# A change to a kernel

A Trainium2 kernel in Tile for eight cores. Each change is traced through the code before it is run; then its result is given, and at the end why.

## The inputs

From the reference program:

~~~python
D_MODEL = 1024
BATCH = 1
SEQ = 256
DEPTH = 2
HEAD_DIM = 64
EPS = 1e-6
WIN_Q_HEADS = 6
WIN_KV_HEADS = 2
WIN_GROUP = WIN_Q_HEADS // WIN_KV_HEADS
WINDOW = 128
WIN_BLOCK = WINDOW
DIFF_HEADS = 4
DIFF_QK_DIM = HEAD_DIM // 2
DIFF_V_DIM = HEAD_DIM
Q_BLOCK = 128
DN_HEADS = 6
DN_DK = HEAD_DIM
DN_DV = HEAD_DIM
DN_CHUNK = 64
CONV_W = 5
WIN_WIDTH = WIN_Q_HEADS * HEAD_DIM
DIFF_WIDTH = DIFF_HEADS * DIFF_V_DIM
DN_WIDTH = DN_HEADS * DN_DV
MIX_WIDTH = WIN_WIDTH + DIFF_WIDTH + DN_WIDTH
IN_SPLITS = (
    WIN_Q_HEADS * HEAD_DIM,
    WIN_KV_HEADS * HEAD_DIM,
    WIN_KV_HEADS * HEAD_DIM,
    DIFF_HEADS * 2 * DIFF_QK_DIM,
    DIFF_HEADS * 2 * DIFF_QK_DIM,
    DIFF_HEADS * DIFF_V_DIM,
    DN_HEADS * (2 * DN_DK + DN_DV),
    DN_HEADS * DN_DV,
    2 * DN_HEADS,
    2 * DN_HEADS,
)
MIX_IN = sum(IN_SPLITS)
D_FF = 2752
kernel_name = 'hybrid_parallel_head_encoder'
~~~

The reference program's inputs, by name, type and shape, before any split over the cores:

~~~text
x: bfloat16 [1, 256, 1024]
ln_ffn1: bfloat16 [2, 1024]
ffn1_w_in: bfloat16 [2, 1024, 5504]
ffn1_w_out: bfloat16 [2, 2752, 1024]
ln_mix: bfloat16 [2, 1024]
w_mix_in: bfloat16 [2, 1024, 2968]
conv_w: bfloat16 [2, 5, 1152]
sink_logits: bfloat16 [2, 6]
diff_lambda: bfloat16 [2, 4, 32]
diff_norm_g: bfloat16 [2, 64]
dn_A_log: bfloat16 [2, 2, 6]
dn_dt_bias: bfloat16 [2, 2, 6]
dn_norm_g: bfloat16 [2, 64]
w_mix_out: bfloat16 [2, 1024, 1024]
ln_ffn2: bfloat16 [2, 1024]
ffn2_w_in: bfloat16 [2, 1024, 5504]
ffn2_w_out: bfloat16 [2, 2752, 1024]
ln_final: bfloat16 [1024]
~~~

## The kernel

This version passes the check below. Parts that the changes do not touch are left out, as marked.

~~~python
import math
import numpy as np
import concourse.bass as bass
from concourse import mybir
ALU = mybir.AluOpType
AF = mybir.ActivationFunctionType
AX = mybir.AxisListType
BF = mybir.dt.bfloat16
F32 = mybir.dt.float32
F16 = mybir.dt.float16
G = [list(range(8))]
EIGHT = ("core_a", "core_b", "hbm")
NEG = -1.0e30
EPS = 1e-6
HC = (115, 115, 114)
WMC = 644
# ... lines 17 to 23 left out
def _tables():
    p = np.arange(128)
    ur = np.zeros((128, 2, 2, 3, 128), np.float32)
    mk = np.zeros((128, 2, 3, 128), np.float32)
    for d in range(2):
        w = d
        for t in range(2):
            for s, it in enumerate((w, 1 - w, 1 - w)):
                l = t * 128 + p[:, None]
                i = it * 128 + p[None, :]
                ur[:, d, t, s, :] = (l <= i) if d == 0 else (l >= i)
        for s in (0, 2):
            bad = (p[None, :] < p[:, None]) if d == 0 else (p[None, :] > p[:, None])
            mk[:, d, s, :] = np.where(bad, NEG, 0.0)
    lv = np.zeros((128, 2, 7, 128), np.float32)
    for l in range(7):
        bj, bi = p[:, None] >> l, p[None, :] >> l
        lv[:, 0, l, :] = (bi & 1 == 1) & (bj == bi - 1)
        lv[:, 1, l, :] = (bj & 1 == 1) & (bi == bj - 1)
# ... lines 43 to 45 left out
    wm = np.where(nd < -128, NEG, 0.0).astype(np.float32)
    per = np.zeros((8, 8), np.float32)
    for r in range(8):
        per[r, 0] = 2.0 ** (-8.0 * (r % 6 + 1) / 6)
        per[r, 1] = 2.0 ** (-8.0 * (r // 2 + 1) / 4)
        per[r, 2] = 1.0 if r % 2 == 0 else 0.0
        per[r, 3] = 1.0 if r % 2 == 1 else 0.0
    bo = np.zeros((128, 128), np.float32)
    bo[:64, :64] = 1
    bo[64:, 64:] = 1
    return ur, mk, lv, nd, wm, per, bo
def kernel(tc, ins, outs):
    nc = tc.nc
    V, S, PE, P, SY = nc.vector, nc.scalar, nc.tensor, nc.gpsimd, nc.sync
# ... lines 60 to 62 left out
    def table(name, arr):
        arr = arr.reshape(arr.shape[0], -1)
# ... lines 65 to 69 left out
    t_ur = table("t_ur", ur_np.astype(b16))
    t_mk = table("t_mk", mk_np.astype(b16))
    t_lv = table("t_lv", lv_np.astype(b16))
    t_nd = table("t_nd", nd_np.astype(b16))
    t_wm = table("t_wm", wm_np.astype(b16))
    t_per = table("t_per", per_np)
    t_bo = table("t_bo", bo_np.astype(b16))
    NOSYNC = mybir.DependencyInfo(mybir.DependencyClass.Sync, mybir.DependencyReason.DATA)
    with (
        tc.sbuf_pool(name="cst", bufs=1) as cst,
# ... lines 80 to 84 left out
    ):
        S.preload_act_table_set("natural_log_exp_and_others")
        pid = SY.snap(SY.partition_id())
        hd = SY.snap(pid % 6)
        dh = SY.snap(pid // 2)
        def bank():
            return psp.tile([128, 512], F32, name="bank")
        x = ins["x"]
        xt = [cst.tile([128, 1024], BF, name=f"xt{h}") for h in range(2)]
        for h in range(2):
# ... lines 95 to 104 stand in the diff
            w = ins[f"{name}_w_in"]
            for k in range(2):
                for c in range(0, 8, 4):
                    i = SY.dma_start(
                        out=t[:, c : c + 4, k * 344 : (k + 1) * 344],
                        in_=w[l, c * 128 : (c + 4) * 128, bass.ds(pid * 344 + k * 2752, 344)].rearrange(
                            "(c p) f -> p c f", p=128
                        ),
                    )
                    if dep is not None:
                        tc.add_manual_dep(i.ins, dep.ins.name, NOSYNC, reason="pace")
            wi[name, l] = t
        def load_wo(name, l, dep=None):
            t = wts.tile([115, 8, 3, 128], BF, name=f"wo_{name}")
            w = ins[f"{name}_w_out"][l].rearrange("(r h) f -> r h f", r=8)
            ii = []
            ii.append(SY.dma_start(out=t[0:114].rearrange("p r c f -> p r (c f)"),
                                   in_=w[:, 0:342, :].rearrange("r (p c) f -> p r (c f)", c=3)))
            ii.append(SY.dma_start(out=t[114:115, :, 0:2, :].rearrange("p r c f -> p r (c f)"),
                                   in_=w[:, 342:344, :].rearrange("r (p c) f -> p r (c f)", c=2)))
            if dep is not None:
                for i in ii:
                    tc.add_manual_dep(i.ins, dep.ins.name, NOSYNC, reason="pace")
            wo[name, l] = t
        wmraw = {}
        wm = {}
        wpk = {}
        def load_wm(l, dep=None):
            t = w1p.tile([128, 2968], BF, name="wmraw")
            i = SY.dma_start(out=t[:], in_=ins["w_mix_in"][l])
            if dep is not None:
                tc.add_manual_dep(i.ins, dep.ins.name, NOSYNC, reason="pace")
            wmraw[l] = t
        def pack_wm(l, engs):
            pk = w1p.tile([128, 8, WMC], BF, name="wpk")
            src = wmraw[l]
            n = [0]
            def cp(o, i):
                e = engs[n[0] % len(engs)]
                n[0] += 1
                (e.copy if e is S else e.tensor_copy)(o, i)
            def six(off, base, w=64):
                cp(pk[:, 0:6, off : off + w], src[:, base : base + 6 * w].rearrange("p (r c) -> p r c", c=w))
                cp(pk[:, 6:8, off : off + w], src[:, base : base + 2 * w].rearrange("p (r c) -> p r c", c=w))
            def kv(off, base):
                for a, b, s in ((0, 3, 0), (3, 6, 1), (6, 8, 0)):
                    cp(pk[:, a:b, off : off + 64],
                       src[:, base + 64 * s : base + 64 * s + 64].unsqueeze(1).broadcast_to([128, b - a, 64]))
            def pair(off, base):
                cp(pk[:, :, off : off + 64].rearrange("p (a b) c -> p a b c", b=2),
                   src[:, base : base + 256].rearrange("p (a c) -> p a c", c=64).unsqueeze(2).broadcast_to([128, 4, 2, 64]))
            six(0, 1408)
            six(64, 1792)
            six(128, 2176)
            six(192, 2560)
            six(256, 0)
            pair(320, 640)
            kv(384, 384)
            pair(448, 896)
            kv(512, 512)
            pair(576, 1152)
            for j, base in enumerate((2944, 2950, 2956, 2962)):
                for a, b, s in ((0, 6, 0), (6, 8, 0)):
                    V.tensor_scalar(out=pk[:, a:b, 640 + j], in0=src[:, base : base + b - a], scalar1=-1.0 if j < 2 else 1.0,
                                    scalar2=None, op0=ALU.mult)
            wpk[l] = pk
        wmo = {}
        def load_wmo(l, dep=None):
            a = wts.tile([128, 6, 128], BF, name=f"wmoa{l}")
            b = wts.tile([64, 4, 128], BF, name=f"wmob{l}")
            w = ins["w_mix_out"][l]
            ii = [
                SY.dma_start(out=a[0:64], in_=w[0:384].rearrange("(r p) f -> p r f", p=64)),
                SY.dma_start(out=a[64:128], in_=w[640:1024].rearrange("(r p) f -> p r f", p=64)),
                SY.dma_start(out=b[:], in_=w[384:640].rearrange("(r p) f -> p r f", p=64)),
            ]
            if dep is not None:
                for i in ii:
# ... lines 183 to 255 stand in the diff
            S.activation(sm[:, 8:10], sm[:, 8:10], AF.Exp)
            V.tensor_tensor(out=sm[:, 7:8], in0=sm[:, 9:10], in1=sm[:, 8:9], op=ALU.subtract)
            V.tensor_scalar(out=sm[:, 7:8], in0=sm[:, 7:8], scalar1=-lam_init, scalar2=None, op0=ALU.add)
            d["sm"] = sm
            prm[l] = d
# ... lines 261 to 271 stand in the diff
        V.memset(oneb[:], 1.0)
        epsc = cst.tile([128, 1], F32, name="epsc")
        V.memset(epsc[:], EPS)
        qkb = cst.tile([128, 1], F32, name="qkb")
        V.memset(qkb[0:64, :], math.log(0.125))
        V.memset(qkb[64:128, :], 0.0)
        wbias = cst.tile([128, 2, 256], F32, name="wbias")
        dbias = cst.tile([128, 256], F32, name="dbias")
        ra, rx, rs, ro, rd, rxt = {}, {}, {}, {}, {}, {}
        bufs = []
        for h in range(2):
            t = rcv.tile([115, 8, 3, 128], BF, name=f"ra{h}")
            bufs += [t[:]]
            for l in range(2):
                for n in ("ffn1", "ffn2"):
                    ra[n, l, h] = t
        for l in range(2):
            for ni, n in enumerate(("mix", "ffn2", "nxt")):
                for h in range(2):
                    if n == "nxt" and l == 1:
                        rx[n, l, h] = rcv.tile([128, 8, 130], BF, name=f"rx_{n}{l}{h}")
                        bufs += [rx[n, l, h][:]]
                        continue
                    par = (3 * l + ni) % 2
                    if (par, h) not in rxt:
                        rxt[par, h] = rcv.tile([128, 8, 128], BF, name=f"rx{par}{h}")
                        bufs += [rxt[par, h][:]]
                    rx[n, l, h] = rxt[par, h]
# ... lines 300 to 305 left out
            wm[l] = rcv.tile([128, 8, WMC], BF, name=f"wm{l}")
            bufs += [rd[l][:], wm[l][:]]
        nsem = 50
        with tc.collective(replica_groups=G, shared_outs=bufs, sems=nsem) as cc:
            sem_i = [0]
            def send(dst, src, repeat=None, rearrange=None):
                s = cc.sems[sem_i[0]]
                sem_i[0] += 1
                kw = dict(repeat=repeat) if repeat else dict(rearrange=rearrange)
# ... lines 315 to 320 stand in the diff
                    b = bank()
                    for c in range(4):
                        PE.matmul(b[:, c * 128 : (c + 1) * 128], lhsT=xt[h][:, (4 * q + c) * 128 : (4 * q + c + 1) * 128],
                                  rhs=idb[:], start=True, stop=True)
                    V.tensor_tensor(out=xg0[h][:, 4 * q : 4 * q + 4, :], in0=b[:].rearrange("p (c t) -> p c t", c=4),
                                    in1=g0[:, 4 * q : 4 * q + 4].unsqueeze(2).broadcast_to([128, 4, 128]), op=ALU.mult)
                junk = w1p.tile([128, 1024], BF, name="sw")
                ssc = cst.tile([128, 1], F32, name=f"ssc{h}")
                S.activation(junk[:], xt[h][:], AF.Square, accum_out=ssc[:])
                dg = cst.tile([128, 128], F32, name=f"dg{h}")
                V.tensor_scalar(out=dg[:], in0=idf[:], scalar1=ssc[:], scalar2=None, op0=ALU.mult)
                b = bank()
                PE.matmul(b[:, 0:128], lhsT=onef[:], rhs=dg[:], start=True, stop=True)
                r = wk.tile([128, 128], F32, name="rstd")
                S.activation(r[:], b[:, 0:128], AF.Ln, scale=1.0 / 1024, bias=epsc[:])
                S.activation(r[:], r[:], AF.Exp, scale=-0.5)
# ... lines 337 to 356 stand in the diff
                r = wk.tile([128, 128], F32, name="rstd")
                S.activation(r[:], b[:, 0:128], AF.Ln, scale=1.0 / 1024, bias=epsc[:])
                S.activation(r[:], r[:], AF.Exp, scale=-0.5)
                return r
            def silu(dst, src, shape, tag):
                p_, f_ = shape
                c = wk.tile([128, f_], F32, name=f"sc{tag}")
                e = wk.tile([128, f_], F32, name=f"se{tag}")
                V.tensor_scalar(out=c[0:p_, :], in0=src, scalar1=-80.0, scalar2=None, op0=ALU.max)
                S.activation(e[0:p_, :], c[0:p_, :], AF.Exp, scale=-1.0)
                S.activation(e[0:p_, :], e[0:p_, :], AF.Ln, bias=1.0)
                S.activation(e[0:p_, :], e[0:p_, :], AF.Exp, scale=-1.0)
# ... lines 369 to 375 stand in the diff
                sq = wk.tile([128, 128], BF, name="sq")
                S.activation(sq[:], xres[h][:], AF.Square)
                b2 = bank()
                PE.matmul(b2[0:1, 0:128], lhsT=oneb[:, 0:1], rhs=sq[:], start=True, stop=True)
                s1 = wk.tile([1, 128], F32, name="s1")
# ... lines 381 to 388 stand in the diff
                    act = wk.tile([115, 3, 128], BF, name="act")
                    for grp in ((0, 1), (2,)):
                        n = len(grp)
                        m = HC[grp[0]]
                        b = bank()
                        bv = b[:].rearrange("p (c g t) -> p c g t", c=2, g=2)
                        for ci, c in enumerate(grp):
# ... lines 396 to 402 left out
                        V.tensor_tensor(out=tv[0:m], in0=b[0:m, 0 : 256 * n].rearrange("p (c t) -> p c t", t=128),
                                        in1=rstds[h][0:m].unsqueeze(1).broadcast_to([m, 2 * n, 128]), op=ALU.mult)
                        e = wk.tile([115, n, 128], F32, name=f"ge{n}")
                        V.tensor_scalar(out=e[0:m], in0=tv[0:m, 0::2, :], scalar1=-80.0, scalar2=None, op0=ALU.max)
                        S.activation(e[0:m], e[0:m], AF.Exp, scale=-1.0)
                        S.activation(e[0:m], e[0:m], AF.Ln, bias=1.0)
                        S.activation(e[0:m], e[0:m], AF.Exp, scale=-1.0)
                        V.tensor_tensor(out=tv[0:m, 0::2, :], in0=tv[0:m, 0::2, :], in1=tv[0:m, 1::2, :], op=ALU.mult)
# ... lines 411 to 416 stand in the diff
                    seq = [(c, r) for c in range(3) for r in range(8)]
                    for j, (c, r) in enumerate(seq):
                        a, ww = ra[name, l, h][0 : HC[c], r, c, :], wt[0 : HC[c], r, c, :]
                        PE.matmul(b[:, 0:128], lhsT=a if last else ww, rhs=ww if last else a, start=(j == 0), stop=(j == 23))
                    if last:
                        xn = wk.tile([128, 128], F32, name="xn")
                        V.scalar_tensor_tensor(out=xn[:], in0=b[:, 0:128], scalar=0.5, in1=xresT[h][:], op0=ALU.mult, op1=ALU.add)
# ... lines 424 to 429 left out
                        V.tensor_tensor(out=fs[:, 0:128], in0=xn[:], in1=gfin[:], op=ALU.mult)
                        send(rx[key + (h,)][:], fs[:], repeat="R p t -> S p R t")
                    else:
                        publish(h, b[:, 0:128], 0.5, key, gk)
# ... lines 434 to 440 stand in the diff
                st = {}
                def proj(bank_, h, c):
                    i0 = None
                    for k in range(8):
                        i = PE.matmul(bank_[:, h * 128 : (h + 1) * 128], lhsT=w[:, k, c * 128 : (c + 1) * 128],
                                      rhs=rx[kin + (h,)][:, k, :], start=(k == 0), stop=(k == 7))
                        i0 = i0 or i
                    return i0
                def headnorm(src, n, tag):
                    sq = w1p.tile([64, n], BF, name=f"hsq{tag}")
                    S.activation(sq[:], src, AF.Square)
                    b = bank()
                    PE.matmul(b[0:64, 0:n], lhsT=oneb[0:64, :], rhs=sq[:], start=True, stop=True)
                    r = w1p.tile([64, n], F32, name=f"hr{tag}")
                    S.activation(r[:], b[0:64, 0:n], AF.Ln, scale=1.0 / 64, bias=epsc[0:64])
                    S.activation(r[:], r[:], AF.Exp, scale=-0.5)
# ... lines 457 to 461 left out
                bt = w1p.tile([128, 2, 2, 2], F32, name="bt")
                def halves(ap):
                    return ap.rearrange("p (a b) -> p a b", a=2)
                def main():
                    pq = bank()
                    bb = bank()
                    xq = w1p.tile([128, 260], BF, name="xq")
                    V.memset(xq[:, 0:2], 0.0)
                    V.memset(xq[:, 258:260], 0.0)
                    t4 = w1p.tile([128, 2, 4], F32, name="t4")
                    for h in range(2):
                        i = proj(pq, h, 0)
                        if h == 0:
                            st["first"] = i
                        for k in range(8):
                            PE.matmul(bb[:, h * 4 : h * 4 + 4], lhsT=rx[kin + (h,)][:, k, :], rhs=w[:, k, 640:644], start=(k == 0), stop=(k == 7))
                        b = bank()
                        PE.matmul(b[:, 0:128], lhsT=onef[0:8, :], rhs=rs[kin + (h,)][:], start=True, stop=True)
                        PE.matmul(b[:, 128:129], lhsT=rs[kin + (h,)][:], rhs=onef[0:8, 0:1], start=True, stop=True)
                        S.activation(rst[:, h, 0:129], b[:, 0:129], AF.Ln, scale=1.0 / 1024, bias=epsc[:])
                        S.activation(rst[:, h, 0:129], rst[:, h, 0:129], AF.Exp, scale=-0.5)
                        V.tensor_tensor(out=xq[:, 2 + h * 128 : 130 + h * 128], in0=pq[:, h * 128 : (h + 1) * 128], in1=rst[:, h, 0:128], op=ALU.mult)
                        V.scalar_tensor_tensor(out=t4[:, h, :], in0=bb[:, h * 4 : h * 4 + 4], scalar=rst[:, h, 128:129], in1=sm[:, 10:14],
# ... lines 485 to 491 stand in the diff
                    S.activation(n4[:], n4[:], AF.Ln, bias=1.0)
                    sp = w1p.tile([128, 2, 4], F32, name="sp")
                    V.scalar_tensor_tensor(out=sp[:], in0=t4[:], scalar=0.0, in1=n4[:], op0=ALU.max, op1=ALU.add)
                    gg = w1p.tile([128, 2, 2], F32, name="gg")
                    V.tensor_tensor(out=gg[:], in0=sp[:, :, 2:4], in1=sm[:, 1:3].unsqueeze(1).broadcast_to([128, 2, 2]), op=ALU.mult)
# ... lines 497 to 501 left out
                    silu(sqk[:], cq[:, 0:256], (128, 256), "a")
                    gcb = bank()
                    for d in range(2):
                        for jt in range(2):
# ... lines 506 to 508 left out
                            for j, (t, hl) in enumerate(ops):
                                PE.matmul(gcb[:, c0 : c0 + 1], lhsT=ur[:, d, t, s, :], rhs=ghl[:, hl, t, d : d + 1],
# ... lines 511 to 514 left out
                    for d in range(2):
                        b = bank()
                        PE.matmul(b[:, 0:384], lhsT=idb[:], rhs=mk[:, d].rearrange("p s i -> p (s i)"), start=True, stop=False)
                        for t, lo in ((d, 0), (1 - d, 128)):
                            for hl in range(2):
                                PE.matmul(b[:, lo:384], lhsT=ghl[:, hl, t, d : d + 1].broadcast_to([128, 128]),
                                          rhs=ur[:, d, t].rearrange("p s i -> p (s i)")[:, lo:384], start=False, stop=(t != d and hl == 1))
# ... lines 522 to 525 left out
                    b = bank()
                    PE.matmul(b[:, 0:256], lhsT=bo[:], rhs=s2[:], start=True, stop=True)
                    rn = w1p.tile([128, 256], F32, name="rn")
                    S.activation(rn[:], b[:, 0:256], AF.Ln, bias=epsc[:])
                    S.activation(rn[:], rn[:], AF.Exp, scale=-0.5, bias=qkb[:])
                    qt = w1p.tile([64, 256], F16, name="qt")
                    kt = w1p.tile([64, 256], F16, name="kt")
# ... lines 533 to 535 left out
                    for d in range(2):
                        dt_ = w1p.tile([128, 3, 128], F16, name=f"dec{d}")
                        df = dt_[:].rearrange("p s i -> p (s i)")
                        S.activation(df[:, 0:256], db[d][:, 0:256], AF.Exp, bias=ngc[:, 3 * d : 3 * d + 1])
                        S.activation(df[:, 256:384], db[d][:, 256:384], AF.Exp, bias=ngc[:, d + 1 : d + 2])
                        dec.append(dt_)
                    S.activation(bt[:, 0], sp[:, :, 0:2], AF.Exp, scale=-1.0)
                    V.tensor_scalar(out=bt[:, 1], in0=bt[:, 0], scalar1=-1.0, scalar2=None, op0=ALU.mult)
                    XB = [bank(), bank()]
                    YB = [bank(), bank()]
                    for d in range(2):
                        for t_ in (XB, YB):
                            PE.matmul(t_[d][:, 0:256], lhsT=idh[:], rhs=x0id[:, 0], start=True, stop=True)
                    kk = bank()
# ... lines 550 to 555 left out
                    for d in range(2):
                        t_ = w1p.tile([128, 3, 128], F16, name=f"nt{d}")
# ... lines 558 to 562 left out
                    X, Y = [x0id[:, 0], x0id[:, 0]], [x0id[:, 0], x0id[:, 0]]
                    for lev in range(7):
                        Z = []
                        zb = []
                        for d in range(2):
                            b = bank()
                            for m in range(2):
                                PE.matmul(b[:, m * 128 : (m + 1) * 128], lhsT=nt[d][:, 2 * m, :], rhs=X[d][:, m, :], start=True, stop=True)
                            zb.append(b)
                        for d in range(2):
# ... lines 573 to 579 stand in the diff
                        if lev < 6:
                            for d in range(2):
                                for m in range(2):
                                    PE.matmul(XB[d][:, m * 128 : (m + 1) * 128], lhsT=Y[d][:, m, :], rhs=Z[d][:, m, :], start=False, stop=True,
                                              skip_group_check=True)
                                xn = wk.tile([128, 2, 128], F16, name=f"X{d}")
                                S.copy(xn[:].rearrange("p m i -> p (m i)"), XB[d][:, 0:256])
                                nx.append(xn)
                        for d in range(2):
# ... lines 589 to 591 left out
                            yn = wk.tile([128, 2, 128], F16, name=f"Y{d}")
# ... lines 593 to 596 left out
                    qk = bank()
# ... lines 598 to 602 left out
                    for d in range(2):
                        t_ = w1p.tile([128, 3, 128], F16, name=f"pt{d}")
                        pt.append(t_)
                    vb = st["vb"]
                    uw, rv, un = [], [], []
                    for d in range(2):
                        b = bank()
# ... lines 610 to 613 left out
                    for d in range(2):
                        b = bank()
                        PE.matmul(b[:, 0:64], lhsT=nt[d][:, 1, :], rhs=uw[d][:], start=True, stop=True)
                        u = w1p.tile([128, 64], BF, name=f"rv{d}")
                        V.scalar_tensor_tensor(out=u[:], in0=b[:, 0:64], scalar=bt[:, 1, 1 - d, d : d + 1], in1=vb[:, d, 1, :],
                                               op0=ALU.mult, op1=ALU.add)
# ... lines 620 to 623 left out
                    ob = bank()
# ... lines 625 to 627 left out
                    for d in range(2):
                        b = bank()
# ... lines 630 to 639 left out
                    V.tensor_tensor(out=r[:], in0=r[:], in1=st["zg"][:], op=ALU.mult)
# ... lines 641 to 643 left out
                def fill():
# ... lines 645 to 661 left out
                    pa, pk_ = bank(), bank()
# ... lines 663 to 706 left out
                    V.scalar_tensor_tensor(out=pd[:], in0=pm[1][:], scalar=dsm[:, 5:6], in1=pm[0][:], op0=ALU.mult, op1=ALU.add)
                    b = bank()
# ... lines 709 to 711 left out
                    for q in range(2):
                        V.scalar_tensor_tensor(out=sw[:, q, :], in0=b[:, q * 256 : (q + 1) * 256], scalar=0.125, in1=wbias[:, q, :],
                                               op0=ALU.mult, op1=ALU.add)
                    yield
                    b = bank()
                    for t in range(2):
                        PE.matmul(b[:, t * 128 : (t + 1) * 128], lhsT=pd[:, t * 128 : (t + 1) * 128], rhs=idb[:], start=True, stop=True)
                    pdt = w1p.tile([128, 256], BF, name="pdt")
                    S.copy(pdt[:], b[:, 0:256])
                    b = bank()
# ... lines 722 to 725 left out
                    V.scalar_tensor_tensor(out=dsend[:], in0=b[0:64, 0:128], scalar=sm[0:64, 5:6], in1=r[:], op0=ALU.mult, op1=ALU.mult)
                    send(rd[l][:], dsend[:], repeat="R p t -> S p R t")
                    wsm = w1p.tile([128, 8], F32, name="wsm")
                    V.reduce_max(wsm[:, 0:2], sw[:], axis=AX.X)
                    V.tensor_scalar(out=wsm[:, 0:2], in0=wsm[:, 0:2], scalar1=sm[:, 0:1], scalar2=-1.0, op0=ALU.max, op1=ALU.mult)
                    yield
                    pw = w1p.tile([128, 2, 256], BF, name="pw")
                    for q in range(2):
                        S.activation(sw[:, q, :], sw[:, q, :], AF.Exp, bias=wsm[:, q : q + 1], accum_out=wsm[:, 2 + q : 3 + q])
                    S.activation(wsm[:, 4:6], wsm[:, 0:2], AF.Exp, bias=sm[:, 0:1])
                    V.tensor_tensor(out=wsm[:, 2:4], in0=wsm[:, 2:4], in1=wsm[:, 4:6], op=ALU.add)
                    V.reciprocal(wsm[:, 6:8], wsm[:, 2:4])
                    for q in range(2):
                        P.tensor_scalar(out=pw[:, q, :], in0=sw[:, q, :], scalar1=wsm[:, 6 + q : 7 + q], scalar2=None, op0=ALU.mult)
                    yield
                    b = bank()
                    for t in range(2):
                        for q in range(2):
                            PE.matmul(b[:, t * 256 + q * 128 : t * 256 + (q + 1) * 128], lhsT=pw[:, q, t * 128 : (t + 1) * 128], rhs=idb[:], start=True, stop=True)
                    pwt = w1p.tile([128, 2, 256], BF, name="pwt")
                    S.copy(pwt[:].rearrange("p t q -> p (t q)"), b[:])
                    b = bank()
# ... lines 748 to 750 left out
                    for h in range(2):
                        send(ro[l, h][0:64], owin[:, h, :], repeat="R p t -> S p R t")
                    zg = w1p.tile([64, 256], F32, name="zg")
                    silu(zg[:], zc[:], (64, 256), "a")
                    P.tensor_scalar(out=zg[:], in0=zg[:], scalar1=sm[0:64, 6:7], scalar2=None, op0=ALU.mult)
                    st["zg"] = zg
# ... lines 757 to 762 left out
                for h in range(2):
                    b = bank()
                    for d in range(4):
                        PE.matmul(b[:, 0:128], lhsT=wb[:, d, :], rhs=rd[l][:, 2 * d + h, :], start=(d == 0), stop=False)
                    for r_ in range(6):
                        PE.matmul(b[:, 0:128], lhsT=wa[:, r_, :], rhs=ro[l, h][:, r_, :], start=False, stop=(r_ == 5))
# ... lines 769 to 792 stand in the diff
                PE.matmul(b[:, h * 128 : (h + 1) * 128], lhsT=xres[h][:], rhs=idf[:], start=True, stop=True)
            for h in range(2):
                t_ = cst.tile([128, 128], F32, name=f"xresT{h}")
                V.tensor_copy(t_[:], b[:, h * 128 : (h + 1) * 128])
                xresT.append(t_)
            ffn("ffn2", 1, [rx["ffn2", 1, h] for h in range(2)], [rstd_row(("ffn2", 1, h)) for h in range(2)],
                ("nxt", 1), None, last=True)
            for h in range(2):
                fr = rx["nxt", 1, h]
                ss = wk.tile([128, 1], F32, name="fss")
                V.reduce_sum(ss[:], fr[:, :, 128:130], axis=AX.XY)
                S.activation(ss[:], ss[:], AF.Ln, scale=1.0 / 1024, bias=epsc[:])
                S.activation(ss[:], ss[:], AF.Exp, scale=-0.5)
                fo = wk.tile([128, 8, 128], BF, name="fo")
                V.tensor_scalar(out=fo[:], in0=fr[:, :, 0:128], scalar1=ss[:], scalar2=None, op0=ALU.mult)
                SY.dma_start(out=out[0, h * 128 : (h + 1) * 128, :], in_=fo[:].rearrange("p r d -> p (r d)"))
            assert sem_i[0] == nsem, sem_i[0]
~~~

## The check

Each version is built for the chip and then run in the instruction-level simulator with its race detector on. The run must end, and the outputs must be finite and agree with the reference within bounds. A version can fail by a data race, a semaphore race, a deadlock, NaN or inf, wrong values, a read of memory that it has not written, or a refusal by the build. The simulator fills memory that was never written with NaN and refuses most reads of bytes that still belong to an earlier tile. Tile gives a tile its slot at its first write; tiles of one tag take their slots in the order in which the code first writes them, while other ready work may be reordered; a deadlock over slots is found when the kernel is built.

## Change 1, to the kernel above

~~~diff
--- before.py
+++ after.py
@@ -95,10 +95,8 @@
             SY.dma_start(out=xt[h][:], in_=x[0, h * 128 : (h + 1) * 128, :])
         idf = cst.tile([128, 128], F32, name="idf")
         SY.dma_start(out=idf[:], in_=t_id[:, :])
-        xo = cst.tile([128, 2, 128], BF, name="xo")
-        SY.dma_start(out=xo[:], in_=x[0, :, bass.ds(pid * 128, 128)].rearrange("(h p) d -> p h d", p=128))
-        g0 = cst.tile([128, 8], BF, name="g0")
-        SY.dma_start(out=g0[:], in_=ins["ln_ffn1"][0, :].rearrange("(c p) -> p c", p=128))
+        gr = cst.tile([13, 128], BF, name="gr")
+        SY.dma_start(out=gr[0:8], in_=ins["ln_ffn1"][0, :].rearrange("(c p) -> c p", p=128))
         wi, wo = {}, {}
         def load_wi(name, l, dep=None):
             t = wts.tile([128, 8, 688], BF, name=f"wi_{name}")
@@ -183,73 +181,81 @@
                     tc.add_manual_dep(i.ins, dep.ins.name, NOSYNC, reason="pace")
             wmo[l] = (a, b)
         load_wi("ffn1", 0)
+        xo = cst.tile([128, 2, 128], BF, name="xo")
+        SY.dma_start(out=xo[:], in_=x[0, :, bass.ds(pid * 128, 128)].rearrange("(h p) d -> p h d", p=128))
+        SY.dma_start(out=gr[8:9], in_=ins["ln_ffn1"][1:2, bass.ds(pid * 128, 128)])
+        SY.dma_start(out=gr[9:11], in_=ins["ln_mix"][:, bass.ds(pid * 128, 128)])
+        SY.dma_start(out=gr[11:13], in_=ins["ln_ffn2"][:, bass.ds(pid * 128, 128)])
         load_wm(0)
         load_wo("ffn1", 0)
-        def cload(name, tab, shape, dt=BF, bc=None):
+        def cload(name, tab, shape, dt=BF, dep=None):
             t = cst.tile(shape, dt, name=name)
             flat = t[:] if len(shape) == 2 else t[:].rearrange(
                 {3: "p a b -> p (a b)", 4: "p a b c -> p (a b c)", 5: "p a b c d -> p (a b c d)"}[len(shape)])
-            SY.dma_start(out=flat, in_=tab[:, :])
+            i = SY.dma_start(out=flat, in_=tab[:, :])
+            if dep is not None:
+                tc.add_manual_dep(i.ins, dep.ins.name, NOSYNC, reason="pace")
             return t
-        per = cst.tile([128, 8], F32, name="per")
-        SY.dma_start(out=per[:], in_=t_per[bass.ds(pid, 1), :].broadcast_to([128, 8]))
-        mk = cload("mk", t_mk, [128, 2, 3, 128])
-        ur = cload("ur", t_ur, [128, 2, 2, 3, 128])
-        lv = cload("lv", t_lv, [128, 2, 7, 128])
-        ndt = cload("ndt", t_nd, [128, 2, 256])
-        wmt = cload("wmt", t_wm, [128, 2, 256])
-        bo = cload("bo", t_bo, [128, 128])
+        def paced(dep, **kw):
+            i = SY.dma_start(**kw)
+            if dep is not None:
+                tc.add_manual_dep(i.ins, dep.ins.name, NOSYNC, reason="pace")
+        def load_rows():
+            per = cst.tile([128, 8], F32, name="per")
+            SY.dma_start(out=per[:], in_=t_per[bass.ds(pid, 1), :].broadcast_to([128, 8]))
+            cr = cst.tile([10, 192], BF, name="cr")
+            SY.dma_start(out=cr[:].rearrange("a (s c) -> a s c", s=3),
+                         in_=ins["conv_w"][:].rearrange("l t (s c) -> (l t) s c", s=3)[:, :, bass.ds(hd * 64, 64)])
+            nr = cst.tile([4, 64], BF, name="nr")
+            SY.dma_start(out=nr[0:2], in_=ins["diff_norm_g"][:, :])
+            SY.dma_start(out=nr[2:4], in_=ins["dn_norm_g"][:, :])
+            sr = cst.tile([1, 266], BF, name="sr")
+            SY.dma_start(out=sr[:, 0:4], in_=ins["dn_A_log"][:, :, bass.ds(hd, 1)].rearrange("l j o -> o (l j)"))
+            SY.dma_start(out=sr[:, 4:8], in_=ins["dn_dt_bias"][:, :, bass.ds(hd, 1)].rearrange("l j o -> o (l j)"))
+            SY.dma_start(out=sr[:, 8:10], in_=ins["sink_logits"][:, bass.ds(hd, 1)].rearrange("l o -> o l"))
+            SY.dma_start(out=sr[:, 10:266], in_=ins["diff_lambda"][:].rearrange("l a b -> (l a b)").unsqueeze(0))
+            mk = cload("mk", t_mk, [128, 2, 3, 128])
+            ur = cload("ur", t_ur, [128, 2, 2, 3, 128])
+            bo = cload("bo", t_bo, [128, 128])
+            return per, cr, nr, sr, mk, ur, bo
+        per, cr, nr, sr, mk, ur, bo = load_rows()
         gcol = {}
-        def load_g(key, src, l):
-            t = cst.tile([128, 1], BF, name=f"g_{key}{l}")
-            SY.dma_start(out=t[:], in_=src[l, bass.ds(pid * 128, 128)].rearrange("(p o) -> p o", o=1))
-            f = cst.tile([128, 2], F32, name=f"gf_{key}{l}")
-            P.tensor_copy(f[:, 0:1], t[:])
-            P.tensor_scalar(out=f[:, 1:2], in0=t[:], scalar1=0.5, scalar2=None, op0=ALU.mult)
-            gcol[key, l] = f
-        load_g("mix", ins["ln_mix"], 0)
-        load_g("ffn2", ins["ln_ffn2"], 0)
-        load_g("ffn1", ins["ln_ffn1"], 1)
-        load_g("mix", ins["ln_mix"], 1)
-        load_g("ffn2", ins["ln_ffn2"], 1)
+        gall = cst.tile([128, 13], F32, name="gall")
+        ghalf = cst.tile([128, 13], F32, name="ghalf")
         gfin = cst.tile([128, 128], BF, name="gfin")
-        SY.dma_start(out=gfin[:], in_=ins["ln_final"][bass.ds(pid * 128, 128)].unsqueeze(0).broadcast_to([128, 128]))
         prm = {}
+        shared = {}
         def load_prm(l):
+            if not shared:
+                b = bank()
+                PE.matmul(b[:, 0:10], lhsT=cr[:, 0:128], rhs=idb[0:10, 0:10], start=True, stop=True)
+                PE.matmul(b[0:64, 16:26], lhsT=cr[:, 128:192], rhs=idb[0:10, 0:10], start=True, stop=True)
+                PE.matmul(b[0:64, 26:30], lhsT=nr[:], rhs=idb[0:4, 0:4], start=True, stop=True)
+                PE.matmul(b[:, 64:330], lhsT=oneb[0:1, 0:1].broadcast_to([1, 128]), rhs=sr[:], start=True, stop=True)
+                pall = cst.tile([128, 330], F32, name="pall")
+                V.tensor_copy(pall[:, 0:10], b[:, 0:10])
+                V.tensor_copy(pall[0:64, 16:30], b[0:64, 16:30])
+                V.tensor_copy(pall[:, 64:330], b[:, 64:330])
+                shared["p"] = pall
+            pall = shared["p"]
             d = {}
-            cw = cst.tile([128, 2, 5], BF, name=f"cw{l}")
-            w = ins["conv_w"]
-            for b, (pa, o) in enumerate(((0, 0), (64, 384))):
-                SY.dma_start(out=cw[pa : pa + 64, 0, :], in_=w[l, :, bass.ds(hd * 64 + o, 64)].rearrange("t c -> c t"))
-            SY.dma_start(out=cw[0:64, 1, :], in_=w[l, :, bass.ds(hd * 64 + 768, 64)].rearrange("t c -> c t"))
-            cwf = cst.tile([128, 2, 5], F32, name=f"cwf{l}")
-            P.tensor_copy(cwf[:, 0, :], cw[:, 0, :])
-            P.tensor_copy(cwf[0:64, 1, :], cw[0:64, 1, :])
             dq = cst.tile([128, 5, 128], BF, name=f"dgq{l}")
             dv = cst.tile([64, 5, 64], BF, name=f"dgv{l}")
             for t in range(5):
-                P.tensor_scalar(out=dq[:, t, :], in0=idb[:], scalar1=cwf[:, 0, t : t + 1], scalar2=None, op0=ALU.mult)
-                P.tensor_scalar(out=dv[:, t, :], in0=idb[0:64, 0:64], scalar1=cwf[0:64, 1, t : t + 1], scalar2=None, op0=ALU.mult)
+                V.tensor_scalar(out=dq[:, t, :], in0=idb[:], scalar1=pall[:, 5 * l + t : 5 * l + t + 1], scalar2=None, op0=ALU.mult)
+            for t in range(5):
+                V.tensor_scalar(out=dv[:, t, :], in0=idb[0:64, 0:64], scalar1=pall[0:64, 16 + 5 * l + t : 17 + 5 * l + t], scalar2=None, op0=ALU.mult)
             d["dq"], d["dv"] = dq, dv
-            raw = cst.tile([128, 8], BF, name=f"raw{l}")
-            SY.dma_start(out=raw[:, 0:1], in_=ins["sink_logits"][l : l + 1, bass.ds(hd, 1)].broadcast_to([128, 1]))
-            for j in range(2):
-                SY.dma_start(out=raw[:, 1 + j : 2 + j], in_=ins["dn_A_log"][l, j : j + 1, bass.ds(hd, 1)].broadcast_to([128, 1]))
-                SY.dma_start(out=raw[:, 3 + j : 4 + j], in_=ins["dn_dt_bias"][l, j : j + 1, bass.ds(hd, 1)].broadcast_to([128, 1]))
-            SY.dma_start(out=raw[0:64, 5:6], in_=ins["diff_norm_g"][l, :].rearrange("(p o) -> p o", o=1))
-            SY.dma_start(out=raw[0:64, 6:7], in_=ins["dn_norm_g"][l, :].rearrange("(p o) -> p o", o=1))
             sm = cst.tile([128, 14], F32, name=f"sm{l}")
-            P.tensor_copy(sm[:, 0:1], raw[:, 0:1])
-            P.memset(sm[:, 10:12], 0.0)
-            P.tensor_copy(sm[:, 12:14], raw[:, 3:5])
+            V.tensor_copy(sm[:, 0:1], pall[:, 72 + l : 73 + l])
+            V.memset(sm[:, 10:12], 0.0)
+            V.tensor_copy(sm[:, 12:14], pall[:, 68 + 2 * l : 70 + 2 * l])
             lam_init = 0.8 - 0.6 * math.exp(-0.3 * l)
-            P.tensor_scalar(out=sm[0:64, 5:6], in0=raw[0:64, 5:6], scalar1=1.0 - lam_init, scalar2=None, op0=ALU.mult)
-            P.tensor_copy(sm[0:64, 6:7], raw[0:64, 6:7])
-            S.activation(sm[:, 1:3], raw[:, 1:3], AF.Exp)
+            V.tensor_scalar(out=sm[0:64, 5:6], in0=pall[0:64, 26 + l : 27 + l], scalar1=1.0 - lam_init, scalar2=None, op0=ALU.mult)
+            V.tensor_copy(sm[0:64, 6:7], pall[0:64, 28 + l : 29 + l])
+            S.activation(sm[:, 1:3], pall[:, 64 + 2 * l : 66 + 2 * l], AF.Exp)
             V.tensor_scalar(out=sm[:, 1:3], in0=sm[:, 1:3], scalar1=-1.0, scalar2=None, op0=ALU.mult)
-            dl = cst.tile([128, 4, 32], BF, name=f"dl{l}")
-            SY.dma_start(out=dl[:].rearrange("p a b -> p (a b)"),
-                         in_=ins["diff_lambda"][l].rearrange("a b -> (a b)").unsqueeze(0).broadcast_to([128, 128]))
+            dl = pall[:, 74 + 128 * l : 202 + 128 * l].rearrange("p (a b) -> p a b", a=4)
             pr = cst.tile([128, 2, 32], F32, name=f"pr{l}")
             V.tensor_tensor(out=pr[:], in0=dl[:, 0::2, :], in1=dl[:, 1::2, :], op=ALU.mult)
             V.reduce_sum(sm[:, 8:10], pr[:], axis=AX.X)
@@ -261,11 +267,11 @@
         idb = cst.tile([128, 128], BF, name="idb")
         V.tensor_copy(idb[:], idf[:])
         idh = cst.tile([128, 128], F16, name="idh")
-        P.tensor_copy(idh[:], idf[:])
-        x0id = cst.tile([128, 2, 2, 128], F16, name="x0id")
-        for a in range(2):
+        x0id = cst.tile([128, 1, 2, 128], F16, name="x0id")
+        def late_consts():
+            V.tensor_copy(idh[:], idf[:])
             for b in range(2):
-                P.tensor_copy(x0id[:, a, b, :], idf[:])
+                V.tensor_copy(x0id[:, 0, b, :], idf[:])
         onef = cst.tile([128, 128], F32, name="onef")
         V.memset(onef[:], 1.0)
         oneb = cst.tile([128, 64], BF, name="oneb")
@@ -315,6 +321,10 @@
                 inc = cc.remote_dma_broadcast_einops(dst, src, remote_sem=s, **kw)
                 cc.wait_inc(s, inc, acquire=[dst])
             xg0 = [rxt[1, h] for h in range(2)]
+            b = bank()
+            PE.matmul(b[:, 0:8], lhsT=gr[0:8, :], rhs=idb[0:8, 0:8], start=True, stop=True)
+            g0 = cst.tile([128, 8], F32, name="g0")
+            V.tensor_copy(g0[:], b[:, 0:8])
             rstd0 = []
             for h in range(2):
                 for q in range(2):
@@ -337,20 +347,24 @@
                 rstd0.append(r)
             xres = [cst.tile([128, 128], F32, name=f"xres{h}") for h in range(2)]
             gx = [cst.tile([128, 128], F32, name=f"gx{h}") for h in range(2)]
-            b = bank()
-            for h in range(2):
-                PE.matmul(b[:, h * 128 : (h + 1) * 128], lhsT=xo[:, h, :], rhs=idb[:], start=True, stop=True)
-            for h in range(2):
-                V.tensor_copy(xres[h][:], b[:, h * 128 : (h + 1) * 128])
-                P.tensor_tensor(out=gx[h][:], in0=xres[h][:], in1=gcol["mix", 0][:, 0:1].broadcast_to([128, 128]), op=ALU.mult)
-            V.scalar_tensor_tensor(out=wbias[:], in0=ndt[:], scalar=per[:, 0:1], in1=wmt[:], op0=ALU.mult, op1=ALU.add)
-            V.tensor_scalar(out=dbias[:], in0=ndt[:, 0, :], scalar1=per[:, 2:3], scalar2=None, op0=ALU.mult)
-            V.scalar_tensor_tensor(out=dbias[:], in0=ndt[:, 1, :], scalar=per[:, 3:4], in1=dbias[:], op0=ALU.mult, op1=ALU.add)
-            V.tensor_scalar(out=dbias[:], in0=dbias[:], scalar1=per[:, 1:2], scalar2=None, op0=ALU.mult)
-            pack_wm(0, [P, V])
-            send(wm[0][:], wpk[0][:], rearrange="R p S f -> S p R f")
-            load_wmo(0)
-            load_prm(0)
+            def own_slices():
+                b = bank()
+                PE.matmul(b[:, 0:13], lhsT=gr[:], rhs=idb[0:13, 0:13], start=True, stop=True)
+                V.tensor_copy(gall[:], b[:, 0:13])
+                V.tensor_scalar(out=ghalf[:], in0=gall[:], scalar1=0.5, scalar2=None, op0=ALU.mult)
+                for key, j in ((("ffn1", 1), 8), (("mix", 0), 9), (("mix", 1), 10), (("ffn2", 0), 11), (("ffn2", 1), 12)):
+                    gcol[key] = (gall[:, j : j + 1], ghalf[:, j : j + 1])
+                b = bank()
+                for h in range(2):
+                    PE.matmul(b[:, h * 128 : (h + 1) * 128], lhsT=xo[:, h, :], rhs=idb[:], start=True, stop=True)
+                for h in range(2):
+                    V.tensor_copy(xres[h][:], b[:, h * 128 : (h + 1) * 128])
+                    scale_gx(h, ("mix", 0))
+            def att_bias(ndt, wmt):
+                V.scalar_tensor_tensor(out=wbias[:], in0=ndt[:], scalar=per[:, 0:1], in1=wmt[:], op0=ALU.mult, op1=ALU.add)
+                V.tensor_scalar(out=dbias[:], in0=ndt[:, 0, :], scalar1=per[:, 2:3], scalar2=None, op0=ALU.mult)
+                V.scalar_tensor_tensor(out=dbias[:], in0=ndt[:, 1, :], scalar=per[:, 3:4], in1=dbias[:], op0=ALU.mult, op1=ALU.add)
+                V.tensor_scalar(out=dbias[:], in0=dbias[:], scalar1=per[:, 1:2], scalar2=None, op0=ALU.mult)
             def rstd_row(key):
                 b = bank()
                 PE.matmul(b[:, 0:128], lhsT=onef[0:8, :], rhs=rs[key][:], start=True, stop=True)
@@ -369,7 +383,7 @@
                 V.tensor_tensor(out=dst, in0=c[0:p_, :], in1=e[0:p_, :], op=ALU.mult)
             def publish(h, b_ap, factor, key, gk):
                 xg = wk.tile([128, 128], BF, name="xg")
-                V.scalar_tensor_tensor(out=xg[:], in0=b_ap, scalar=gcol[gk][:, (1 if factor == 0.5 else 0) : (2 if factor == 0.5 else 1)],
+                V.scalar_tensor_tensor(out=xg[:], in0=b_ap, scalar=gcol[gk][1 if factor == 0.5 else 0],
                                        in1=gx[h][:], op0=ALU.mult, op1=ALU.add)
                 send(rx[key + (h,)][:], xg[:], repeat="R p t -> S p R t")
                 V.scalar_tensor_tensor(out=xres[h][:], in0=b_ap, scalar=float(factor), in1=xres[h][:], op0=ALU.mult, op1=ALU.add)
@@ -381,8 +395,8 @@
                 S.copy(s1[:], b2[0:1, 0:128])
                 send(rs[key + (h,)][:], s1[:], repeat="R p t -> S (R p) t")
             def scale_gx(h, gk):
-                P.tensor_tensor(out=gx[h][:], in0=xres[h][:], in1=gcol[gk][:, 0:1].broadcast_to([128, 128]), op=ALU.mult)
-            def ffn(name, l, rhs, rstds, key, gk, last=False, gnext=None):
+                S.activation(gx[h][:], xres[h][:], AF.Copy, scale=gcol[gk][0])
+            def ffn(name, l, rhs, rstds, key, gk, last=False, gnext=None, mid=None):
                 w = wi[name, l]
                 first = None
                 for h in range(2):
@@ -411,6 +425,8 @@
                         V.tensor_tensor(out=act[0:m, grp[0] : grp[0] + n, :], in0=tv[0:m, 0::2, :], in1=e[0:m], op=ALU.mult)
                         send(ra[name, l, h][0:m, :, grp[0] : grp[0] + n, :], act[0:m, grp[0] : grp[0] + n, :],
                              repeat="R p c t -> S p R c t")
+                if mid is not None:
+                    mid()
                 wt = wo[name, l]
                 for h in range(2):
                     b = bank()
@@ -434,7 +450,7 @@
                         if gnext is not None:
                             scale_gx(h, gnext)
                 return first
-            def mixer(l, key, gk, gnext):
+            def mixer(l, key, gk, gnext, on_conv):
                 sm, dgq, dgv = prm[l]["sm"], prm[l]["dq"], prm[l]["dv"]
                 w = wm[l]
                 kin = ("mix", l)
@@ -485,7 +501,8 @@
                                                op0=ALU.mult, op1=ALU.add)
                     cq = bank()
                     for t in range(5):
-                        PE.matmul(cq[:, 0:256], lhsT=dgq[:, t, :], rhs=xq[:, t : t + 256], start=(t == 0), stop=(t == 4))
+                        st["conv"] = PE.matmul(cq[:, 0:256], lhsT=dgq[:, t, :], rhs=xq[:, t : t + 256], start=(t == 0), stop=(t == 4))
+                    on_conv(st["conv"])
                     n4 = w1p.tile([128, 2, 4], F32, name="n4")
                     V.scalar_tensor_tensor(out=n4[:], in0=t4[:], scalar=-1.0, in1=t4[:], op0=ALU.mult, op1=ALU.max)
                     S.activation(n4[:], n4[:], AF.Exp, scale=-1.0)
@@ -573,7 +590,7 @@
                             z = wk.tile([128, 2, 128], F16, name=f"z{d}")
                             for m in range(2):
                                 V.scalar_tensor_tensor(out=z[:, m, :], in0=zb[d][:, m * 128 : (m + 1) * 128],
-                                                       scalar=bt[:, 1, (d if m == 0 else 1 - d), d : d + 1], in1=lv[:, 1 - d, lev, :],
+                                                       scalar=bt[:, 1, (d if m == 0 else 1 - d), d : d + 1], in1=late["lv"][:, 1 - d, lev, :],
                                                        op0=ALU.mult, op1=ALU.mult)
                             Z.append(z)
                             nx, ny = [], []
@@ -769,24 +786,40 @@
                     publish(h, b[:, 0:128], 1.0, key, gk)
                     scale_gx(h, gnext) if gnext is not None else None
                 return st["first"]
-            f1 = ffn("ffn1", 0, xg0, rstd0, ("mix", 0), ("mix", 0), gnext=("ffn2", 0))
-            m1 = mixer(0, ("ffn2", 0), ("ffn2", 0), ("ffn1", 1))
-            load_wi("ffn2", 0, f1)
-            load_wo("ffn2", 0, f1)
-            load_wm(1, f1)
-            load_wi("ffn1", 1, m1)
-            load_wo("ffn1", 1, m1)
-            load_wmo(1, m1)
-            load_prm(1)
-            pack_wm(1, [P])
+            def mid0():
+                own_slices()
+                pack_wm(0, [V])
+                send(wm[0][:], wpk[0][:], rearrange="R p S f -> S p R f")
+                late_consts()
+                load_prm(0)
+            late = {}
+            def conv0(dep):
+                late["lv"] = cload("lv", t_lv, [128, 2, 7, 128], dep=dep)
+                ndt = cload("ndt", t_nd, [128, 2, 256], dep=dep)
+                wmt = cload("wmt", t_wm, [128, 2, 256], dep=dep)
+                att_bias(ndt, wmt)
+                load_wmo(0, dep)
+                load_wi("ffn2", 0, dep)
+                load_wo("ffn2", 0, dep)
+                load_wm(1, dep)
+                load_wi("ffn1", 1, dep)
+                load_wo("ffn1", 1, dep)
+                load_wmo(1, dep)
+                paced(dep, out=gfin[:], in_=ins["ln_final"][bass.ds(pid * 128, 128)].unsqueeze(0).broadcast_to([128, 128]))
+            def conv1(dep):
+                load_wi("ffn2", 1, dep)
+                load_wo("ffn2", 1, dep)
+            ffn("ffn1", 0, xg0, rstd0, ("mix", 0), ("mix", 0), gnext=("ffn2", 0), mid=mid0)
+            mixer(0, ("ffn2", 0), ("ffn2", 0), ("ffn1", 1), conv0)
+            def mid1():
+                pack_wm(1, [V])
+                load_prm(1)
+            ffn("ffn2", 0, [rx["ffn2", 0, h] for h in range(2)], [rstd_row(("ffn2", 0, h)) for h in range(2)],
+                ("nxt", 0), ("ffn1", 1), gnext=("mix", 1), mid=mid1)
             send(wm[1][:], wpk[1][:], rearrange="R p S f -> S p R f")
-            f2 = ffn("ffn2", 0, [rx["ffn2", 0, h] for h in range(2)], [rstd_row(("ffn2", 0, h)) for h in range(2)],
-                     ("nxt", 0), ("ffn1", 1), gnext=("mix", 1))
-            load_wi("ffn2", 1, f2)
-            load_wo("ffn2", 1, f2)
             ffn("ffn1", 1, [rx["nxt", 0, h] for h in range(2)], [rstd_row(("nxt", 0, h)) for h in range(2)],
                 ("mix", 1), ("mix", 1), gnext=("ffn2", 1))
-            mixer(1, ("ffn2", 1), ("ffn2", 1), None)
+            mixer(1, ("ffn2", 1), ("ffn2", 1), None, conv1)
             xresT = []
             b = bank()
             for h in range(2):
~~~

### Trace

1. The hunks in order, without judgement.
- Loads: `xo` moves after `load_wi("ffn1", 0)`; `g0` becomes rows 0 to 7 of `gr` [13,128]; rows 8 to 12 hold this core's slices of `ln_ffn1[1]`, `ln_mix` and `ln_ffn2`.
- `cload` gains `dep`; `paced` and `load_rows` are new (`per`, `cr`, `nr`, `sr`, `mk`, `ur`, `bo`).
- `load_g` goes; `gall`, `ghalf` come; the load of `gfin` moves.
- `load_prm` reads a shared `pall` [128,330], made by four matmuls in one bank.
- `idh` and `x0id` (now [128,1,2,128]) are filled in `late_consts`.
- `g0` comes from a matmul. `own_slices` and `att_bias` become functions.
- `publish` and `scale_gx` use tuples; `scale_gx` runs on ScalarE. `ffn` gains `mid`, `mixer` gains `on_conv`, and `lv` becomes `late["lv"]`.
- The driver is reordered: `mid0`, `conv0`, `mid1`, `conv1`.

2. Are the rows of `gr` transposed to the right columns? `gr[0:8]` takes "(c p) -> c p", so row c holds g[128c..128c+127]. The matmul with `lhsT=gr[0:8, :]` and `rhs=idb[0:8, 0:8]` gives out[p,c] = gr[c,p], the old `g0` layout. The full matmul contracts K = 13 and reads rows 0 to 12. Four DMAs write 0..7, 8, 9..10 and 11..12, which leaves no row unwritten. Column 8 is ffn1[1], 9 and 10 are mix 0 and 1, 11 and 12 are ffn2 0 and 1, as the `gcol` loop lists them. Both operands start at partition 0 and are bf16. This agrees.

3. Do the columns of `pall` match their readers? `cr` is [10,192]: row 5l+t, with 64 columns each from bases 0, 384 and 768. Its first 128 columns put q channels on partitions 0..63 and k channels on 64..127, in columns 0..9. Columns 128..191 put v on partitions 0..63, columns 16..25. `nr` gives 26, 27 (diff norm) and 28, 29 (dn norm). `sr` has 4+4+2+256 = 266 columns, landing at 64..329.
For l = 0: conv reads 0..4 and 16..20, A_log 64:66, dt 68:70, sink 72, lambda 74:202. For l = 1: 5..9, 21..25, 66:68, 70:72, 73, 202:330. All lie within what the three `tensor_copy` lines wrote; columns 10..15 and the upper half of 16..29 are never read.

4. Four matmuls with `start=True` share one bank. Does a later start damage an earlier result? The Trainium skill's page on PSUM states that the first-matmul flag clears only the has-written bits and not the data; nothing here accumulates onto earlier columns, and the column ranges 0..9, 16..25, 26..29 and 64..329 are disjoint. The last column is 329, below 512, so one bank holds them. Values are bf16 times 1.0, so the sums are exact. The weight `oneb[0:1, 0:1].broadcast_to([1, 128])` has a zero step along the free dimension, a legal element step, with K = 1 against `sr` [1,266]. Closed.

5. Are `idb` and `oneb` defined before use? `load_rows` runs before them and uses neither. The `g0` matmul follows `V.tensor_copy(idb[:], idf[:])`. `load_prm(0)` is first called inside `mid0`, long after `V.memset(oneb[:], 1.0)`. Likewise `scale_gx`, `gcol` and `late` are names of the enclosing function, bound before the calls that read them.

6. Who writes `xres`, `gx` and `gcol` before ffn1's first `publish`? `ffn("ffn1", 0, ..., mid=mid0)` runs its hidden half, then `mid()`, whose first call is `own_slices()`: it writes `gall`, `ghalf`, both `xres`, and both `gx` through `scale_gx(h, ("mix", 0))`. `publish` comes in the second half. The printed lines of the hidden half use `rstds` and not `xres`. The order closes it.

7. Is the new `scale_gx` legal and equal? `S.activation(gx, xres, AF.Copy, scale=gcol[gk][0])` takes a [128,1] fp32 SBUF operand. The Trainium skill's ScalarE page lists scale as an immediate or a per-partition pointer. `xres` has the channel on partitions (`lhsT=xo[:, h, :]`), so a per-partition scale is the old product. `publish` picks element 1 for factor 0.5 and element 0 for 1.0; both exist in each tuple, for all five keys the driver passes.

8. `x0id` loses its second plane. Does a reader use index 1? The printed readers all say `x0id[:, 0]`: the XB and YB seeds and the first X and Y. `late_consts` writes `[:, 0, 0]` and `[:, 0, 1]`, and runs in `mid0` before the mixer. The left-out lines near 533 to 562 and 589 to 596 could mention `x0id` or `lv`; nothing printed says so.

9. Does the mixer read `wbias`, `dbias`, `wmo[0]` or `late["lv"]` before `conv0` makes them? `main` prints everything from `pq = bank()` to the conv matmuls, and the call `on_conv(st["conv"])` follows directly. `late["lv"]` is read at the levels, after it. `wbias` is read in `fill`, and `fill` feeds `st["zg"]` to `main`, so the two interleave. The interleaving lines, 757 to 762, and the place of `dbias` in 663 to 706 are left out. The printed `wbias` reader stands well into `fill`, after both `pa, pk_` and `pd`, so no printed line puts it ahead of the conv. The question stays with unseen lines and shows no fault.

10. Can the moved loads deadlock over slots? `load_wm(1, dep)` takes the tag `wmraw` again; its earlier tile is read by `pack_wm(0, [V])` in `mid0`, which needs nothing of the mixer. `load_wi("ffn1", 1)` and `load_wo("ffn1", 1)` follow ffn1 layer 0, whose matmuls precede the mixer's input. `conv1` loads `wi_ffn2` and `wo_ffn2` after `ffn("ffn2", 0)`. Every load waits for a conv matmul; that matmul needs `dgq`, `xq` and `wm[0]`, none from those loads. For its slot, `wpk` for layer 1 waits only for the send of `wm[0]`. There is no cycle.

11. Do the sends still count 50, and is a receive buffer overwritten early? Each send of before remains once: `wm[0]` now after ffn1's four activation sends, `wm[1]` after ffn2 layer 0. Each takes its own semaphore by index, the same on every core. `wm[l]` has its own tile per layer, written once. The parity buffers keep their publish and read order.

12. Are the new operands legal? `idh`, `x0id`, `dq`, `dv` and the packing move from GpSimd to VectorE with plain SBUF operands starting at partition 0. PSUM is read only by VectorE copies, one PSUM input each. `dl` is a view of `pall`; both products start in one quadrant. Added SBUF bytes are about 2.7 KiB per partition against about 1.4 KiB removed, so growth is small. The conv taps remain fp32 scalars against bf16 `idb`.

13. Weighing: columns, rows, first writes, banks, semaphores and slots close. The riskiest new access is the read of `wbias` and `dbias`, now written in `conv0`; the call `on_conv(st["conv"])` before the rest of `main` closes it as far as printed lines go. The forecast is a pass, with the left-out interleaving of `fill` as the remaining doubt.

Verdict before the run: it passes the check (chance of passing: 80 in 100).

### Result

The version passed the check.

## Why change 1 passed

A near version read memory that it had not written, or went out of bounds:

~~~text
concourse.bass_interp.WorkerFailure: Worker process crashed during simulation: 1 (exit code 1), 2 (exit code 1), 3 (exit code 1), 4 (exit code 1), 5 (exit code 1), 6 (exit code 1), 7 (exit code 1), 8 (exit code 1)
Worker 1 raised RuntimeError: Attempt to read data for psum tensor bank_445 (id: 14) accessed memory that's potentially conflicting with
- bank_246 (line 91, id: 7)
(The other workers' errors are in this exception's `raised`, and on stderr.)
~~~

From that version to this one:

~~~diff
--- before.py
+++ after.py
@@ -231,9 +231,9 @@
                 PE.matmul(b[:, 0:10], lhsT=cr[:, 0:128], rhs=idb[0:10, 0:10], start=True, stop=True)
                 PE.matmul(b[0:64, 16:26], lhsT=cr[:, 128:192], rhs=idb[0:10, 0:10], start=True, stop=True)
-                PE.matmul(b[0:64, 32:36], lhsT=nr[:], rhs=idb[0:4, 0:4], start=True, stop=True)
+                PE.matmul(b[0:64, 26:30], lhsT=nr[:], rhs=idb[0:4, 0:4], start=True, stop=True)
                 PE.matmul(b[:, 64:330], lhsT=oneb[0:1, 0:1].broadcast_to([1, 128]), rhs=sr[:], start=True, stop=True)
                 pall = cst.tile([128, 330], F32, name="pall")
                 V.tensor_copy(pall[:, 0:10], b[:, 0:10])
-                V.tensor_copy(pall[0:64, 16:36], b[0:64, 16:36])
+                V.tensor_copy(pall[0:64, 16:30], b[0:64, 16:30])
                 V.tensor_copy(pall[:, 64:330], b[:, 64:330])
                 shared["p"] = pall
@@ -252,6 +252,6 @@
             V.tensor_copy(sm[:, 12:14], pall[:, 68 + 2 * l : 70 + 2 * l])
             lam_init = 0.8 - 0.6 * math.exp(-0.3 * l)
-            V.tensor_scalar(out=sm[0:64, 5:6], in0=pall[0:64, 32 + l : 33 + l], scalar1=1.0 - lam_init, scalar2=None, op0=ALU.mult)
-            V.tensor_copy(sm[0:64, 6:7], pall[0:64, 34 + l : 35 + l])
+            V.tensor_scalar(out=sm[0:64, 5:6], in0=pall[0:64, 26 + l : 27 + l], scalar1=1.0 - lam_init, scalar2=None, op0=ALU.mult)
+            V.tensor_copy(sm[0:64, 6:7], pall[0:64, 28 + l : 29 + l])
             S.activation(sm[:, 1:3], pall[:, 64 + 2 * l : 66 + 2 * l], AF.Exp)
             V.tensor_scalar(out=sm[:, 1:3], in0=sm[:, 1:3], scalar1=-1.0, scalar2=None, op0=ALU.mult)
~~~

The easiest place to break was the evacuation of the shared bank in `load_prm`. Its matmuls write columns 0:10 and 64:330 on all partitions, and 16:26 and 26:30 on partitions 0 to 63. The three copies read exactly those: 0:10, 16:30 on 0:64, and 64:330. `V.tensor_copy(pall[0:64, 16:30], b[0:64, 16:30])` is safe because 16:26 and 26:30 meet without a gap.

In the near version the third matmul wrote `b[0:64, 32:36]` while one copy read `b[0:64, 16:36]`. Columns 26 to 31, six fp32 words per partition, had no writer in this tile. The message reports a read of `bank_445` that conflicts with `bank_246`. It names no instruction, but in PSUM the two versions differ only in the third matmul's columns and in this copy's range, and the version without the gap passed, so this copy is the read that was refused.

The rule comes from the check and the message: most reads of bytes that still belong to an earlier tile are refused, even if the value is never used, and this copy's read was one of them. The Trainium skill's PSUM page adds that a first matmul clears bits over the bank but leaves unwritten data, so old bytes stay in such a gap. By the code, the near version's stale `pall` columns 26 to 31 would feed no later reader; on a chip, not run.

The trace in hindsight. The forecast was right. Steps 3 and 4 came nearest: they list the matmul columns 0..9, 16..25, 26..29 and 64..329 and check the readers of `pall` against the copies. Neither says that the copies read only columns the matmuls wrote, which is the real risk; step 13 names `wbias` and `dbias` as riskiest instead.

Step 12 is false in "about 1.4 KiB removed": half of `x0id` 512, `dl` 512, `cwf` 80, `load_g` tiles 50, `cw` 40, `raw` 32 and `g0` 16 make 1,242 bytes, about 1.2 KiB. The added 2,756 bytes are right.

Step 10 is too broad in "that matmul needs `dgq`, `xq` and `wm[0]`, none from those loads", which holds for layer 0 only. Layer 1's conv matmul needs `wm[1]`, which is packed from the `load_wm(1, dep)` of `conv0`. There is still no cycle, because the loads of `conv0` wait for nothing of layer 1's mixer, and the loads of `conv1` feed only the last `ffn`.

Steps 8 and 9 rested partly on left-out lines. The pass settles their doubts for this build in the simulator.

To carry over. When several matmuls pack small results into one PSUM bank and a copy evacuates them as a range, check that the written columns cover every column and partition of that range without a gap, even columns nobody uses later.
